# A change to a kernel

A Trainium2 kernel in Tile for eight cores. Each change is traced through the code before it is run; then its result is given, and at the end why.

## The inputs

From the reference program:

~~~python
D_MODEL = 1024
BATCH = 1
SEQ = 4096
DEPTH = 1
D_MIX = D_MODEL
POOL_WIDTH = D_MIX // 2
RWKV_WIDTH = D_MIX - POOL_WIDTH
POOL_WINDOWS = (2, 4, 8, 16)
POOL_GROUPS = len(POOL_WINDOWS)
POOL_GROUP_DIM = POOL_WIDTH // POOL_GROUPS
RWKV_HEAD_DIM = 64
RWKV_HEADS = RWKV_WIDTH // RWKV_HEAD_DIM
DECAY_LORA = 64
ICLR_LORA = 64
GN_EPS = 64e-5
NORM_EPS = 1e-6
OFF_POOL_V = 0
OFF_POOL_G = OFF_POOL_V + POOL_WIDTH
OFF_R = OFF_POOL_G + POOL_WIDTH
OFF_K = OFF_R + RWKV_WIDTH
OFF_V = OFF_K + RWKV_WIDTH
OFF_WD = OFF_V + RWKV_WIDTH
OFF_AD = OFF_WD + DECAY_LORA
OFF_RG = OFF_AD + ICLR_LORA
D_IN_PROJ = OFF_RG + RWKV_WIDTH
SHIFT_COLS = OFF_RG - OFF_R
kernel_name = "hymba_pool_rwkv7_hybrid"
_drawn_inputs = setup_float32
def setup_float32(seed: int = 0) -> dict:
    key = jax.random.key(0)
    ks = jax.random.split(key, 24)
    f = jnp.float32
    L = DEPTH
    nrm = lambda k, shp, sc: jax.random.normal(k, shp, f) * sc
    return {
        "x": jax.random.normal(ks[0], (BATCH, SEQ, D_MODEL), f),
        "c": jax.random.normal(ks[1], (BATCH, D_MODEL), f),
        "w_ada": nrm(ks[2], (L, D_MODEL, 3 * D_MODEL), D_MODEL ** -0.5),
        "b_ada": nrm(ks[3], (L, 3 * D_MODEL), 0.01),
        "norm_gain": 1.0 + nrm(ks[4], (L, D_MODEL), 0.05),
        "w_in": nrm(ks[5], (L, D_MODEL, D_IN_PROJ), D_MODEL ** -0.5),
        "pool_w": nrm(ks[6], (L, POOL_GROUPS, POOL_GROUP_DIM, POOL_GROUP_DIM), POOL_GROUP_DIM ** -0.5),
        "pool_scale": 1.0 + nrm(ks[7], (L, POOL_WIDTH), 0.1),
        "mu": jax.random.uniform(ks[8], (L, SHIFT_COLS), f),
        "w0": jax.random.uniform(ks[9], (L, RWKV_WIDTH), f, minval=-6.0, maxval=1.0),
        "w_lora_up": nrm(ks[10], (L, DECAY_LORA, RWKV_WIDTH), 0.1 * DECAY_LORA ** -0.5),
        "a0": nrm(ks[11], (L, RWKV_WIDTH), 0.1),
        "a_lora_up": nrm(ks[12], (L, ICLR_LORA, RWKV_WIDTH), 0.1 * ICLR_LORA ** -0.5),
        "k_k": 0.85 + nrm(ks[13], (L, RWKV_WIDTH), 0.05),
        "k_a": 1.0 + nrm(ks[14], (L, RWKV_WIDTH), 0.05),
        "r_k": nrm(ks[15], (L, RWKV_HEADS, RWKV_HEAD_DIM), 0.1),
        "lnx_w": 1.0 + nrm(ks[16], (L, RWKV_WIDTH), 0.05),
        "lnx_b": nrm(ks[17], (L, RWKV_WIDTH), 0.01),
        "w_out": nrm(ks[18], (L, D_MIX, D_MODEL), D_MIX ** -0.5),
        "final_gain": 1.0 + nrm(ks[19], (D_MODEL,), 0.05),
    }
def setup_float32(seed=0):
    import zlib
    import numpy as np
    out = dict(_drawn_inputs(seed))
    spreads = {}
    factors = {'b_ada': 4.5, 'w_lora_up': 8.0, 'a0': 3.273, 'lnx_w': 3.616, 'lnx_b': 27.007}
    for name, (base, spread) in spreads.items():
        noise = np.random.default_rng([zlib.crc32(name.encode()), seed]).standard_normal(out[name].shape)
        drawn = base * np.exp(spread * noise) if base else spread * noise
        out[name] = __import__('jax').numpy.asarray(drawn.astype(out[name].dtype))
    for name, factor in factors.items():
        out[name] = (out[name] * factor).astype(out[name].dtype)
    return out
def setup_inputs():
    return {k: jnp.asarray(v).astype(jnp.bfloat16) for k, v in setup_float32(0).items()}
~~~

## The kernel

This version passes the check below. Parts that the changes do not touch are left out, as marked.

~~~python
import contextlib
import math
import numpy as np
import ml_dtypes
from concourse import mybir
import concourse.bass as bass
from concourse.libnrt import CoreAddress, get_dma_mask_from_physical, logical_to_physical_core_id
BF = mybir.dt.bfloat16
F32 = mybir.dt.float32
AF = mybir.ActivationFunctionType
ALU = mybir.AluOpType
ET = mybir.EngineType
RG = [list(range(8))]
NS = 2
TG = 256
# ... lines 16 to 21 stand in the diff
    p = np.arange(128)
    cols = {}
    parts = []
    pos = 0
    def add(name, a):
        nonlocal pos
        a = np.asarray(a, np.float32).reshape(128, -1)
        cols[name] = (pos, pos + a.shape[1])
        parts.append(a)
        pos += a.shape[1]
    s = p[:, None]
    t = p[None, :]
    same = (s // 64) == (t // 64)
    add("ident", s == t)
    add("tin", same & (s <= t))
    add("tex", same & (s < t))
    add("blk", same)
    add("blkm", same / 64.0)
    add("cen", (s == t) - same / 64.0)
    sl = (p % 64)[:, None]
    c = np.arange(64)[None, :]
    add("i64", sl == c)
    add("mab", np.concatenate([-(sl < c).astype(np.float32), -(sl <= c).astype(np.float32)], 1))
    add("mak", np.concatenate([(sl < c), (sl <= c)], 1))
    add("m2", (sl % 2 == 0) & (c == sl + 1))
# ... lines 47 to 61 stand in the diff
            if i < len(x):
                x[i]()
            if i < len(y):
                y[i]()
def kernel(tc, ins, outs):
    nc = tc.nc
    V, A, G, T = nc.vector, nc.scalar, nc.gpsimd, nc.tensor
    cols, cst_np = _consts()
    cst_d = nc.inline_tensor(cst_np, name="cst_tab")
# ... lines 71 to 77 stand in the diff
        ps = es.enter_context(tc.psum_pool(name="ps", bufs=1))
        def S(name, shape, dt=BF, tag=None, bufs=1):
            return sb.tile(list(shape), dt, name=name, tag=tag or name, bufs=bufs)
        def pw_(name, shape=(128, 512), dt=F32):
            return ps.tile(list(shape), dt, tag="w", bufs=6, name=name)
        def pj_(name, shape=(128, 512), dt=F32):
# ... lines 84 to 98 stand in the diff
        pw = S("pw", [128, 4, 128])
        vrow = {}
        pos = 0
        for nm, n in (("c", 8), ("b_ada", 24), ("norm_gain", 8), ("mu", 13), ("a0", 4), ("k_k", 4), ("k_a", 4),
                      ("r_k", 4), ("lnx_w", 4), ("lnx_b", 4), ("pool_scale", 4)):
# ... lines 104 to 132 stand in the diff
            a, b = cols[n]
            return cst[:, a:b]
        ident = C("ident")
        i64 = C("i64")
        p18 = A.preload_act_table_set("silu_and_others")
        early = []
        def E(inst):
            tc.add_manual_dep(inst.ins, p18.ins.name, NOSYNC, reason="table set")
            early.append(inst.ins.name)
            return inst
        half = S("half", [128, 8], F32)
        G.memset(half[:], -0.5)
# ... lines 145 to 150 left out
        def vv(nm, i=0, n=1):
            return vt[:, vrow[nm] + i:vrow[nm] + i + n]
# ... lines 153 to 166 left out
        for a in range(4):
            E(A.activation(jk[:], xs[:, a, :], AF.Square, accum_out=ssq[:, a:a + 1]))
        E(A.activation(jk[0:32, :], xh, AF.Square, accum_out=ssq[0:32, 4:5]))
        rstd = S("rstd", [128, 5], F32)
        V.tensor_scalar(rstd[:], ssq[:], 1.0 / 1024, 1e-6, ALU.mult, ALU.add)
        G.tensor_tensor(rstd[:], rstd[:], half[:, 0:5], ALU.pow)
        for a in range(4):
            V.tensor_scalar(xs[:, a, :], xs[:, a, :], rstd[:, a:a + 1], None, ALU.mult)
        V.tensor_scalar(xh, xh, rstd[0:32, 4:5], None, ALU.mult)
        mod = S("mod", [128, 24], F32)
        V.tensor_tensor(mod[:], mod_g[:].rearrange("p r f -> p (r f)"), vv("b_ada", 0, 24), ALU.add)
# ... lines 178 to 184 stand in the diff
            for a in range(4):
                T.transpose(tp[:, 32 + a * 128:32 + (a + 1) * 128], xs[:, a, k * 128:(k + 1) * 128], ident)
            for s in range(NS):
                for o, src in ((uT[s][:, k, 0:16], tp[:, 16 * s:16 * s + 16]),
                               (uT[s][:, k, 16:TG + 16], tp[:, 32 + s * TG:32 + (s + 1) * TG])):
                    if s == 1 and o.shape[-1] > 16:
# ... lines 191 to 197 stand in the diff
        V.tensor_scalar(oka[:], vv("k_a", 0, 4), -1.0, 1.0, ALU.mult, ALU.add)
        ha0 = S("ha0", [128, 4], F32)
        V.tensor_scalar(ha0[:], vv("a0", 0, 4), 0.5, None, ALU.mult)
        brk = S("brk", [128, 4, 128])
        for i in range(4):
            V.tensor_scalar(brk[:, i, :], C("blk"), vv("r_k", i), None, ALU.mult)
        eps12 = S("eps12", [128, 2], F32)
        G.memset(eps12[:, 0:1], 1e-12)
        G.memset(eps12[:, 1:2], 64e-5)
        def proj(s, colbase, halo):
# ... lines 208 to 214 stand in the diff
            return main
        def shift(s, i, out, mtile):
            main = proj(s, 1024 + i * 128, 1)
            A.activation(mtile, main[:, 0:TG], AF.Copy, scale=vv("mu", i))
            V.scalar_tensor_tensor(out, main[:, 1:TG + 1], omu[:, i:i + 1], mtile, ALU.mult, ALU.add)
        lw, aa, sg = [], [], []
        th = S("th", [65, TG], tag="th")
        G.memset(th[64:65, :], 1.0)
        for s in range(NS):
# ... lines 224 to 226 left out
            E(A.activation(th[0:64, :], wa[0:64, :], AF.Tanh))
            lws = S(f"lw{s}", [128, NT, 512])
            for a in range(NT):
                z = pw_("z")
                mm(z[:], th[:, a * 128:(a + 1) * 128], wup[:])
                zt = S("zt", [128, 512], F32, tag="f32")
                E(A.activation(zt[:], z[:], AF.Tanh, scale=0.5))
                G.tensor_scalar(lws[:, a, :], zt[:], 0.5, 0.5, ALU.mult, ALU.add)
            aas = S(f"aa{s}", [128, 4, TG])
            for cp in range(2):
                aps = pw_("aps")
                for ci in range(2):
                    ct = cp * 2 + ci
                    mm(aps[:, ci * TG:(ci + 1) * TG], aup[64:128, ct * 128:(ct + 1) * 128], wa[64:128, :])
                    E(A.activation(aas[:, ct, :], aps[:, ci * TG:(ci + 1) * TG], AF.Tanh, bias=ha0[:, ct:ct + 1], scale=0.5))
                G.tensor_scalar(aas[:, cp * 2:cp * 2 + 2, :], aas[:, cp * 2:cp * 2 + 2, :], 0.5, 0.5, ALU.mult, ALU.add)
            sgs = S(f"sg{s}", [128, 8, TG])
# ... lines 244 to 249 stand in the diff
        p6 = A.preload_act_table_set("natural_log_exp_and_others")
        for n in early:
            tc.add_manual_dep(p6.ins, n, NOSYNC, reason="table set")
# ... lines 253 to 260 stand in the diff
        dg = S("dg", [128, 4, 128], tag="f32")
        def fold_gate():
            for h in range(2):
                gp = pw_("gp")
                for k in range(4):
                    kk_ = h * 4 + k
                    V.tensor_scalar(dg[:, k, :], ident, mod[:, 16 + kk_:17 + kk_], None, ALU.mult)
                    mm(gp[:, k * 128:(k + 1) * 128], onesb[:], dg[:, k, :])
# ... lines 269 to 274 stand in the diff
        ev = S("ev", [128, 9, 4, 128])
        G.memset(ev[:, 0], 0.0)
        class Seg:
            pass
        def channel_pair(q_, cp):
# ... lines 280 to 294 stand in the diff
            ssp = pw_("ssp", (128, 2, TG))
            mm(ssp[:], C("blk"), sq[:])
            lns = tmp("lns", F32, tag="f32")
            L(A.activation(lns[:], ssp[:], AF.Ln, bias=eps12[:, 0:1]))
            rs = tmp("rs")
            L(A.activation(rs[:], lns[:], AF.Exp, scale=-0.5))
            cin = pw_("cin", (128, 2, TG))
            cex = pw_("cex", (128, 2, TG))
            for ci in range(2):
                sl = slice((cp * 2 + ci) * 128, (cp * 2 + ci) * 128 + 128)
                for t in range(NT):
                    ts = slice(t * 128, (t + 1) * 128)
                    mm(cin[:, ci, ts], lw[s][:, t, sl], C("tin"))
                    mm(cex[:, ci, ts], lw[s][:, t, sl], C("tex"))
            ein, eex, en = tmp("ein"), tmp("eex"), tmp("en_", tag="en")
            L(A.activation(ein[:], cin[:], AF.Exp, scale=-CDEC))
            L(A.activation(en[:], cin[:], AF.Exp, scale=CDEC))
            L(A.activation(eex[:], cex[:], AF.Exp, scale=-CDEC))
            V.tensor_copy(q_.DT[:, cs, :], ein[:].rearrange("p a (c s) -> p a c s", s=64)[:, :, :, 63])
            kk, t1, bb = tmp("kk"), tmp("t1"), tmp("bb")
            for ci in range(2):
                ct = cp * 2 + ci
                V.scalar_tensor_tensor(kk[:, ci, :], k[:, ci, :], vv("k_k", ct), rs[:, ci, :], ALU.mult, ALU.mult)
# ... lines 318 to 329 stand in the diff
            bps = pw_("bps", (128, 2, TG))
            for ci in range(2):
                mm(bps[:, ci, :], brk[:, cp * 2 + ci, :], rk[:, ci, :])
# ... lines 333 to 339 stand in the diff
                for ci in range(2):
                    for t in range(NT):
                        T.transpose(tp[:, (ci * 2 + t) * 128:(ci * 2 + t + 1) * 128], src[:, ci, t * 128:(t + 1) * 128], ident)
                view = tp[:].rearrange("p (u c) -> p u c", c=64)
                if neg:
                    A.activation(dst, view, AF.Copy, scale=-1.0)
                else:
                    V.tensor_copy(dst, view)
            for src, k0, msk in ((bt, 0, "mab"), (kt, 2, "mak")):
                banks = [pw_("abk", (128, 2, NT, 2, 64)) for _ in range(2)]
                for ci in range(2):
                    for t in range(NT):
                        for q in range(2):
                            for p in range(2):
                                c0 = t * 128 + q * 64
# ... lines 355 to 360 left out
        def inverse(q_):
            AB = q_.AB
            XT = S("XT", [128, 16, 64], tag="XT")
# ... lines 364 to 370 left out
            for b in LEVELS:
# ... lines 372 to 374 left out
                def mk(bank, lhs, rhs, side, u, q, uo, start=True):
                    def f():
                        h = slice(q * 64, q * 64 + 64)
                        rv = rhs[h, u, :].rearrange("x (n h b) -> x n h b", h=2, b=b)[:, :, side, :]
# ... lines 379 to 406 left out
        def solve(q_):
            AB, RHS, XT, btm, ktm, vtm = q_.AB, q_.RHS, q_.XT, q_.btm, q_.ktm, q_.vtm
# ... lines 409 to 442 left out
            for q in range(2):
                A.copy(Pm[:, :, :, q, :], pb[q][:])
            lb = [pw_("lb", (128, 4, NT, 64)) for _ in range(2)]
            for ct, t, p, u, o in units():
                for q in range(2):
                    mm(lb[q][o, ct, t, :], btm[Hq[q], u, :], ZQ[Hq[q], u, 64:128], True, False)
                for q in range(2):
                    mm(lb[q][o, ct, t, :], ktm[Hq[q], u, :], vtm[Hq[q], u, :], False, True)
            for q in range(2):
                A.copy(Lm[:, :, :, q, :], lb[q][:])
            gb = [pw_("gb", (128, 4, NT, 64)) for _ in range(2)]
            for ct, t, p, u, o in units():
                for q in range(2):
                    mm(gb[q][o, ct, t, :], ZQ[Hq[q], u, 0:64], AB[Hq[q], 1, u, :])
# ... lines 457 to 465 stand in the diff
            q_.YQ = YQ
            yb = [pw_("yb", (128, 4, NT, 64)) for _ in range(2)]
            for ct in range(4):
                for t in range(NT):
                    for p in range(2):
                        u = ct * 4 + t * 2 + p
                        o = slice(p * 64, p * 64 + 64)
                        for i in range(2):
                            for q in range(2):
                                h = slice(q * 64, q * 64 + 64)
                                if i == 0:
                                    mm(yb[q][o, ct, t, :], ZQ[h, u, 64:128], AB[h, 1, u, :], True, False)
                                else:
                                    mm(yb[q][o, ct, t, :], vtm[h, u, :], AB[h, 3, u, :], False, True)
            for q in range(2):
                A.copy(YQ[:].rearrange("x c (t q s) -> x c t q s", q=2, s=64)[:, :, :, q, :], yb[q][:])
        def scan(q_):
            ST = S("ST", [128, 5, 4, 128], tag="ST")
            q_.ST = ST
            G.memset(ST[:, 0, :, 64:128], 0.0)
            V.tensor_copy(ST[:, 0, :, 0:64], i64.unsqueeze(1).to_broadcast([128, 4, 64]))
            for c in range(4):
                t, q = divmod(c, 2)
                bk = [pw_("sc", (128, 2, 128)) for _ in range(2)]
                def mk(j, ci, p, i):
                    def f():
                        h = slice(p * 64, p * 64 + 64)
                        ct = j * 2 + ci
                        if i == 0:
                            mm(bk[j][h, ci, :], q_.Pm[h, ct, t, q, :], ST[h, c, ct, :], True, False)
                        else:
                            mm(bk[j][h, ci, 64:128], i64[h], q_.Lm[h, ct, t, q, :], False, True)
                    return f
                Z = [[[mk(j, ci, p, i) for ci in range(2) for i in range(2)] for p in range(2)] for j in range(2)]
# ... lines 500 to 506 stand in the diff
                def mkt(ci, p):
                    def f():
                        h = slice(p * 64, p * 64 + 64)
                        T.transpose(tb[ci][h, :], ST[h, 4, j * 2 + ci, 0:64], i64[h])
                    return f
                zig([mkt(0, 0)], [mkt(0, 1)], [mkt(1, 0)], [mkt(1, 1)])
                for ci in range(2):
                    V.tensor_copy(snd[:, j * 2 + ci, 0:64], tb[ci][:])
            V.tensor_copy(snd[:, :, 64:128], ST[:, 4, :, 64:128])
        def exchange(q_):
            if q_.s:
                V.tensor_copy(ev[:, 0, :, 64:128], ev[:, 8, :, 64:128])
            ev8 = ev[:, 1:9]
            with tc.collective(replica_groups=RG, shared_outs=[ev8], sems=1) as cc:
                (recv,) = cc.sems
                cc.remote_dma_broadcast_einops(ev8.rearrange("p r c n -> p r (c n)"), q_.snd[:].rearrange("p c n -> p (c n)"),
                                               remote_sem=recv, repeat="R p f -> S p R f")
                cc.wait_inc(recv, 16, acquire=[ev8])
        def hmat(q_):
            HT = S("HT", [128, 4, TG], tag="XT")
            q_.HT = HT
            hb = [pw_("hb", (128, 2, TG)) for _ in range(2)]
            def mk(j, ci, c, p):
                def f():
                    h = slice(p * 64, p * 64 + 64)
                    ct = j * 2 + ci
                    mm(hb[j][h, ci, c * 64:c * 64 + 64], q_.ST[h, c, ct, 0:64], q_.GT[h, ct, c * 64:c * 64 + 64])
                return f
            Z = [[[mk(j, ci, c, p) for ci in range(2) for c in range(4)] for p in range(2)] for j in range(2)]
            zig(Z[0][0], Z[0][1], Z[1][0], Z[1][1])
            for j in range(2):
                A.copy(HT[:, j * 2:j * 2 + 2, :], hb[j][:])
        def pool_branch(q_):
# ... lines 540 to 567 stand in the diff
                bk = [pw_("pfx", (128, 2, 64)) for _ in range(2)]
                def mk(j, ci, p):
                    def f():
                        h = slice(p * 64, p * 64 + 64)
                        ct = j * 2 + ci
                        mm(bk[j][h, ci, :], ev[h, r + 1, ct, 0:64], ev[h, r, ct, 64:128])
                    return f
                Z = [[[mk(j, ci, p) for ci in range(2)] for p in range(2)] for j in range(2)]
                if r or s:
                    zig(Z[0][0], Z[0][1], Z[1][0], Z[1][1])
                    for j in range(2):
                        o = ev[:, r + 1, j * 2:j * 2 + 2, 64:128]
                        V.tensor_tensor(o, bk[j][:], o, ALU.add)
# ... lines 581 to 633 stand in the diff
                V.tensor_scalar(fs[:, 2:3], fs[:, 2:3], 1.0 / 1024, 1e-6, ALU.mult, ALU.add)
                G.tensor_tensor(fs[:, 3:4], fs[:, 2:3], half[:, 0:1], ALU.pow)
                for h in range(2):
                    hs = slice(h * 512, h * 512 + 512)
                    V.scalar_tensor_tensor(xo[:, a, hs], hps[h][:], fs[:, 3:4], fg[:, hs], ALU.mult, ALU.mult)
        def gather(q_):
            s = q_.s
            xo = q_.xo
            with tc.collective(replica_groups=RG, shared_outs=[gat[s]], sems=NT, stream=f"out{s}") as cc:
                for arm in tc.SwitchCoreId([ET.Pool], n=128):
                    r = arm.logical % 8
                    p0 = logical_to_physical_core_id(arm.logical - r, 0)
                    t0 = CoreAddress.from_physical(p0)
                    if r:
                        m = get_dma_mask_from_physical(arm.pa.phys, p0)
                        for a in range(NT):
                            cc.remote_dma(gat[s, r - 1, :, a, :], xo[:, a, :], remote_sem=cc.sems[a], pid=t0.pnc, routing_id=t0.rid, dma_engine_mask=m)
                    else:
                        n = sum(bin(get_dma_mask_from_physical(logical_to_physical_core_id(arm.logical + i, 0), p0)).count("1") for i in range(1, 8))
                        cc.wait_entry_barrier(synchronizes=[gat[s]])
                        for a in range(NT):
                            cc.wait_inc(cc.sems[a], n, acquire=[gat[s, :, :, a, :]])
            ov = outs[0][0].rearrange("(s r a p) d -> s p r a d", s=NS, r=8, p=128)
            with tc.If(pid == 0):
                for a in range(NT):
                    D.dma_start(out=ov[s, :, 0, a, :], in_=xo[:, a, :])
                    D.dma_start(out=ov[s, :, 1:8, a, :], in_=gat[s, :, :, a, :].rearrange("r p d -> p r d"))
# ... lines 661 to 691 stand in the diff
~~~

## The check

Each version is built for the chip and then run in the instruction-level simulator with its race detector on. The run must end, and the outputs must be finite and agree with the reference within bounds. A version can fail by a data race, a semaphore race, a deadlock, NaN or inf, wrong values, a read of memory that it has not written, or a refusal by the build. The simulator fills memory that was never written with NaN and refuses most reads of bytes that still belong to an earlier tile. Tile gives a tile its slot at its first write; tiles of one tag take their slots in the order in which the code first writes them, while other ready work may be reordered; a deadlock over slots is found when the kernel is built.

## Change 1, to the kernel above

~~~diff
--- before.py
+++ after.py
@@ -16,6 +16,7 @@
 NT = 2
 CDEC = math.exp(-0.5)
 LEVELS = (2, 4, 8, 16, 32)
+DBL = ("kk", "t1", "bb", "ein")
 def input_shard_spec():
     return {"w_ada": (None, None, ("core_a", "core_b", "hbm"))}
 def _consts():
@@ -47,15 +48,26 @@
     for b in LEVELS:
         lc = (np.arange(32)[None, :] // b) * 2 * b + np.arange(32)[None, :] % b
         add(f"mp{b}", (sl // (2 * b) == lc // (2 * b)) & ((sl // b) % 2 == 1))
+    ti = np.arange(128)[None, :]
+    for g, win in enumerate((2, 4, 8, 16)):
+        add(f"bm{g}", ((s <= ti) & (s > ti - win)) / win - (s == ti))
+    bx = np.zeros((4, 128, 128), np.float32)
+    for g, win in enumerate((2, 4, 8, 16)):
+        bx[g] = np.where(s >= 96, (s - 128 > ti - win) / win, 0.0)
+        bx[g, :16] = ((s - 16 > ti - win) / win)[:16]
+    for g in range(4):
+        add(f"bx{g}", bx[g])
     return cols, np.concatenate(parts, 1).astype(ml_dtypes.bfloat16)
 def _core_table():
-    tab = np.zeros((8, 128, 65), np.float32)
+    tab = np.zeros((8, 128, 513), np.float32)
+    i = np.arange(128)
     for r in range(8):
-        tab[r, :, 0] = 0.0 if r == 0 else 1.0
+        tab[r, :, 512] = 0.0 if r == 0 else 1.0
         for g, win in enumerate((2, 4, 8, 16)):
-            tt = np.arange(16)
-            tab[r, :, 1 + 16 * g:17 + 16 * g] = np.maximum(win / (tt + 1.0), 1.0) if r == 0 else 1.0
-    return tab
+            cnt = np.minimum(i + 1, win) if r == 0 else np.full(128, win)
+            m = ((i[:, None] <= i[None, :]) & (i[:, None] > i[None, :] - win)) / cnt[None, :]
+            tab[r, :, g * 128:(g + 1) * 128] = m - np.eye(128)
+    return tab.astype(ml_dtypes.bfloat16)
 def zig(a0, a1, b0, b1):
     for x, y in ((a0, b1), (a1, b0)):
         for i in range(max(len(x), len(y))):
@@ -71,7 +83,7 @@
     ctab_d = nc.inline_tensor(_core_table(), name="core_tab")
     gat = nc.dram_tensor("gat", [NS, 7, 128, NT, 1024], BF)
     def mm(o, l, r, start=True, stop=True):
-        T.matmul(o, lhsT=l, rhs=r, start=start, stop=stop, skip_group_check=True)
+        return T.matmul(o, lhsT=l, rhs=r, start=start, stop=stop, skip_group_check=True)
     NOSYNC = mybir.DependencyInfo(mybir.DependencyClass.NoSync, mybir.DependencyReason.DATA)
     with contextlib.ExitStack() as es:
         sb = es.enter_context(tc.sbuf_pool(name="sb", bufs=1))
@@ -84,15 +96,16 @@
             return ps.tile(list(shape), dt, tag="pj", bufs=2, name=name)
         pid = nc.sync.partition_id()
         D = nc.sync
-        pre = S("pre", [128, 8192], tag="wout")
+        pre = S("pre", [128, 8192], tag="pre")
         xs = pre[:, 0:4096].rearrange("p (a d) -> p a d", d=1024)
         wada = pre[:, 4096:7168].rearrange("p (k n) -> p k n", n=384)
         xh = pre[0:32, 7168:8192]
         cst = S("cst", [128, cst_np.shape[1]])
-        ctab = S("ctab", [128, 65], F32)
+        ctab = S("ctab", [128, 513])
         vr = S("vr", [96, 128])
         W1 = S("W1", [128, 8, 1664])
-        W2 = S("W2", [128, 8, 1536])
+        W2 = S("W2", [128, 8, 1024], tag="W2")
+        W3 = S("W3", [128, 8, 512])
         fg = S("fg", [128, 1024])
         wup = S("wup", [65, 512])
         aup = S("aup", [128, 512])
@@ -104,29 +117,31 @@
             vrow[nm] = pos
             src = ins[nm]
             src = src[0, :] if nm != "r_k" else src[0].rearrange("h n -> (h n)")
-            G.dma_start(out=vr[pos:pos + n, :], in_=src.rearrange("(a b) -> a b", b=128))
+            (A if nm in ("c", "b_ada", "norm_gain") else G).dma_start(out=vr[pos:pos + n, :], in_=src.rearrange("(a b) -> a b", b=128))
             pos += n
         NV = pos
-        D.dma_start(out=xs[:, 0:2, :], in_=ins["x"][0, bass.ds(pid * TG, TG), :].rearrange("(a p) d -> p a d", p=128))
+        D.dma_start(out=wada, in_=ins["w_ada"][0].rearrange("(k p) n -> p k n", p=128))
         D.dma_start(out=cst[:], in_=cst_d[:, :])
-        D.dma_start(out=xs[:, 2:4, :], in_=ins["x"][0, bass.ds(pid * TG + 2048, TG), :].rearrange("(a p) d -> p a d", p=128))
+        for sg_ in range(2):
+            for a in range(2):
+                D.dma_start(out=xs[:, sg_ * 2 + a, :], in_=ins["x"][0, bass.ds(pid * TG + (sg_ * 2048 + a * 128), 128), :])
         D.dma_start(out=xh[0:16, :], in_=ins["x"][0, bass.ds((pid * TG + 4080) % 4096, 16), :])
         D.dma_start(out=xh[16:32, :], in_=ins["x"][0, bass.ds(pid * TG + 2032, 16), :])
-        D.dma_start(out=wada, in_=ins["w_ada"][0].rearrange("(k p) n -> p k n", p=128))
-        D.dma_start(out=ctab[:], in_=ctab_d[bass.ds(pid, 1)].rearrange("o p f -> p (o f)"))
         w_in = ins["w_in"][0].rearrange("(k p) n -> p k n", p=128)
-        def ldw(dst, c0, c1, o):
-            D.dma_start(out=dst[:, :, o:o + c1 - c0], in_=w_in[:, :, c0:c1])
-        ldw(W1, 2560, 2688, 1536)
+        def ldw(dst, c0, c1, o, ks=2):
+            for k in range(0, 8, ks):
+                D.dma_start(out=dst[:, k:k + ks, o:o + c1 - c0], in_=w_in[:, k:k + ks, c0:c1])
+        ldw(W1, 2560, 2688, 1536, 4)
         D.dma_start(out=wup[0:64, :], in_=ins["w_lora_up"][0])
         D.dma_start(out=wup[64:65, :], in_=ins["w0"][:, :])
         D.dma_start(out=aup[64:128, :], in_=ins["a_lora_up"][0])
-        ldw(W2, 2688, 3200, 1024)
-        ldw(W2, 512, 1024, 512)
+        D.dma_start(out=ctab[:], in_=ctab_d[bass.ds(pid, 1)].rearrange("o p f -> p (o f)"))
+        ldw(W2, 2688, 3200, 512)
+        ldw(W2, 512, 1024, 0)
         for cp in range(2):
-            for i in range(3):
-                ldw(W1, 1024 + i * 512 + cp * 256, 1024 + i * 512 + cp * 256 + 256, i * 512 + cp * 256)
-        ldw(W2, 0, 512, 0)
+            for i in (1, 0, 2):
+                ldw(W1, 1024 + i * 512 + cp * 256, 1024 + i * 512 + cp * 256 + 256, i * 512 + cp * 256, 4)
+        ldw(W3, 0, 512, 0)
         D.dma_start(out=pw[:], in_=ins["pool_w"][0].rearrange("g i o -> i g o"))
         D.dma_start(out=fg[:], in_=ins["final_gain"][:].partition_broadcast(128))
         def C(n):
@@ -178,7 +193,8 @@
         s1 = S("s1", [128, 8], F32)
         V.scalar_tensor_tensor(s1[:], mod[:, 8:16], 1.0, vv("norm_gain", 0, 8), ALU.add, ALU.mult)
         uT = [S(f"uT{s}", [128, 8, TG + 16]) for s in range(NS)]
-        hm = ctab[:, 0:1]
+        hm = S("hm", [128, 1], F32)
+        V.tensor_copy(hm[:], ctab[:, 512:513])
         for k in range(8):
             tp = pw_("tp", (128, 544), BF)
             T.transpose(tp[:, 0:32], xh[:, k * 128:(k + 1) * 128], ident[0:32, 0:32])
@@ -191,7 +207,7 @@
                         E(A.activation(o, src, AF.Identity, bias=mod[:, k:k + 1], scale=s1[:, k:k + 1]))
                     else:
                         V.tensor_scalar(o, src, s1[:, k:k + 1], mod[:, k:k + 1], ALU.mult, ALU.add)
-        V.tensor_scalar(uT[0][:, :, 0:16], uT[0][:, :, 0:16], hm, None, ALU.mult)
+        V.tensor_scalar(uT[0][:, :, 0:16], uT[0][:, :, 0:16], hm[:], None, ALU.mult)
         omu = S("omu", [128, 13], F32)
         V.tensor_scalar(omu[:], vv("mu", 0, 13), -1.0, 1.0, ALU.mult, ALU.add)
         oka = S("oka", [128, 4], F32)
@@ -208,7 +224,7 @@
             if 1024 <= colbase < 2688:
                 W, cb = W1, colbase - 1024
             else:
-                W, cb = W2, colbase if colbase < 1024 else colbase - 1664
+                W, cb = W2, colbase - 512 if colbase < 1024 else colbase - 2176
             main = pj_("pj", (128, TG + halo))
             for k in range(8):
                 mm(main[:], W[:, k, cb:cb + 128], uT[s][:, k, 16 - halo:TG + 16], k == 0, k == 7)
@@ -244,6 +260,8 @@
             for i in range(8):
                 gate = proj(s, (2688 + i * 128) if i < 4 else (512 + (i - 4) * 128), 0)
                 E(A.activation(sgs[:, i, :], gate[:], AF.Silu))
+                if i >= 4:
+                    V.tensor_scalar(sgs[:, i, :], sgs[:, i, :], vv("pool_scale", i - 4), None, ALU.mult)
             lw.append(lws)
             aa.append(aas)
             sg.append(sgs)
@@ -253,8 +271,9 @@
         def L(inst):
             tc.add_manual_dep(inst.ins, p6.ins.name, NOSYNC, reason="table set")
             return inst
-        wout = S("wout", [128, 8, 1024])
-        D.dma_start(out=wout[:], in_=ins["w_out"][0].rearrange("(a p) n -> p a n", p=128))
+        wout = S("wout", [128, 8, 1024], tag="W2")
+        for k in range(0, 8, 2):
+            D.dma_start(out=wout[:, k:k + 2, :], in_=ins["w_out"][0, k * 128:(k + 2) * 128, :].rearrange("(a p) n -> p a n", p=128))
         gbc = S("gbc", [128, 1024], tag="jk")
         onesb = S("onesb", [128, 128])
         G.memset(onesb[:], 1.0)
@@ -269,6 +288,8 @@
                 V.tensor_copy(gbc[:, h * 512:(h + 1) * 512], gp[:])
             for k in range(8):
                 G.tensor_tensor(wout[:, k, :], wout[:, k, :], gbc[:], ALU.mult)
+        fold_gate()
+        ABt = S("ABt", [128, NS, 4, 16, 64], tag="pre")
         PPt = S("PPt", [128, 5, 16, 64])
         G.memset(PPt[:], 0.0)
         PP = {b: PPt[:, i] for i, b in enumerate(LEVELS)}
@@ -280,15 +301,15 @@
             s = q_.s
             cs = slice(cp * 2, cp * 2 + 2)
             us = slice(cp * 8, cp * 8 + 8)
-            rkv = S("rkv", [128, 3, 2, TG], tag="rkv")
-            for i in range(3):
+            rkv = S("rkv", [128, 3, 2, TG], tag="rkv", bufs=2)
+            for i in (1, 0, 2):
                 for ci in range(2):
                     m = S("m", [128, TG], tag="m", bufs=2)
                     shift(s, 4 * i + cp * 2 + ci, rkv[:, i, ci, :], m[:])
             r, k, v = rkv[:, 0], rkv[:, 1], rkv[:, 2]
             a = aa[s][:, cs, :]
             def tmp(nm, dt=BF, tag=None):
-                return S(nm, [128, 2, TG], dt, tag=tag or nm)
+                return S(nm, [128, 2, TG], dt, tag=tag or nm, bufs=2 if (tag or nm) in DBL else 1)
             sq = tmp("sq", tag="en")
             for ci in range(2):
                 L(A.activation(sq[:, ci, :], k[:, ci, :], AF.Square, scale=vv("k_k", cp * 2 + ci)))
@@ -318,12 +339,12 @@
                 V.tensor_scalar(t1[:, ci, :], a[:, ci, :], vv("k_a", ct), oka[:, ct:ct + 1], ALU.mult, ALU.add)
             V.tensor_tensor(t1[:], k, t1[:], ALU.mult)
             V.tensor_tensor(bb[:], kk[:], a, ALU.mult)
-            AR = S("AR", [128, 2, 2, TG], tag="AR")
+            AR = S("AR", [128, 2, 2, TG], tag="AR", bufs=3)
+            q_.AR.append(AR)
             V.tensor_tensor(AR[:, 0], kk[:], eex[:], ALU.mult)
             V.tensor_tensor(AR[:, 1], r, ein[:], ALU.mult)
-            G.tensor_copy(q_.RR[:, cs, :], AR[:, 1])
             rk = tmp("rk", tag="kk")
-            G.tensor_tensor(rk[:], r, t1[:], ALU.mult)
+            V.tensor_tensor(rk[:], r, t1[:], ALU.mult)
             bt, kt = bb, t1
             V.tensor_tensor(bt[:], bb[:], en[:], ALU.mult)
             V.tensor_tensor(kt[:], t1[:], en[:], ALU.mult)
@@ -333,7 +354,8 @@
             V.tensor_tensor(q_.bon[:, cs, :], bps[:], v, ALU.mult)
             for ci in range(2):
                 ct = cp * 2 + ci
-                V.tensor_scalar(q_.bon[:, ct, :], q_.bon[:, ct, :], vv("lnx_b", ct), None, ALU.add)
+                V.scalar_tensor_tensor(q_.bon[:, ct, :], q_.bon[:, ct, :], vv("lnx_b", ct), sg[s][:, ct, :], ALU.add, ALU.mult)
+                V.tensor_scalar(sg[s][:, ct, :], sg[s][:, ct, :], vv("lnx_w", ct), None, ALU.mult)
             for src, dst, neg in ((AR[:, 0], q_.RHS[:, us, 0:64], False), (bt[:], q_.btm[:, us, :], True),
                                   (kt[:], q_.ktm[:, us, :], False), (v, q_.vtm[:, us, :], False)):
                 tp = pw_("tpk", (128, 512), BF)
@@ -457,9 +479,10 @@
             GT = S("GT", [128, 4, TG], tag="GT")
             q_.GT = GT
             for q in range(2):
-                gv = GT[:].rearrange("x c (t q s) -> x c t q s", q=2, s=64)[:, :, :, q, :]
-                rv = q_.RR[:].rearrange("x c (t q s) -> x c t q s", q=2, s=64)[:, :, :, q, :]
-                V.tensor_tensor(gv, gb[q][:], rv, ALU.add)
+                for cp in range(2):
+                    gv = GT[:, cp * 2:cp * 2 + 2, :].rearrange("x c (t q s) -> x c t q s", q=2, s=64)[:, :, :, q, :]
+                    rv = q_.AR[cp][:, 1].rearrange("x c (t q s) -> x c t q s", q=2, s=64)[:, :, :, q, :]
+                    V.tensor_tensor(gv, gb[q][:, cp * 2:cp * 2 + 2], rv, ALU.add)
         def yloc(q_):
             AB, vtm, ZQ = q_.AB, q_.vtm, q_.ZQ
             YQ = S("YQ", [128, 4, TG], tag="Pm")
@@ -500,7 +523,7 @@
                 zig(Z[0][0], Z[0][1], Z[1][0], Z[1][1])
                 for j in range(2):
                     V.tensor_tensor(ST[:, c + 1, j * 2:j * 2 + 2, :], bk[j][:], q_.DT[:, j * 2:j * 2 + 2, c:c + 1].to_broadcast([128, 2, 128]), ALU.mult)
-            snd = S("snd", [128, 4, 128], tag="snd")
+            snd = S("snd", [128, 4, 128], tag="dT")
             q_.snd = snd
             for j in range(2):
                 tb = [pw_("tcore", (128, 64), BF) for _ in range(2)]
@@ -540,28 +563,33 @@
             s = q_.s
             yTp = S("yTp", [128, 4, TG], tag="yTp")
             q_.yTp = yTp
-            for gi in range(4):
-                win = 2 << gi
-                pv = S("pv", [128, TG + 16], F32, tag="pv")
-                sAB = [S("sA", [128, TG + 16], F32, tag="sA"), S("sB", [128, TG + 16], F32, tag="sB")]
-                main = proj(s, gi * 128, 16)
-                A.activation(pv[:], main[:], AF.Copy)
-                cur = pv
-                sh = 1
-                lo = 0
-                for i in range(gi + 1):
-                    d = sAB[i % 2]
-                    lo += sh
-                    G.tensor_tensor(d[:, lo:], cur[:, lo:], cur[:, lo - sh:TG + 16 - sh], ALU.add)
-                    cur = d
-                    sh *= 2
-                if s == 0:
-                    G.tensor_tensor(cur[:, 16:32], cur[:, 16:32], ctab[:, 1 + 16 * gi:17 + 16 * gi], ALU.mult)
-                dd = S("dd", [128, TG], tag="dd")
-                V.scalar_tensor_tensor(dd[:], cur[:, 16:], 1.0 / win, pv[:, 16:], ALU.mult, ALU.subtract)
-                yp = pj_("yp", (128, TG))
-                mm(yp[:], pw[:, gi, :], dd[:])
-                V.scalar_tensor_tensor(yTp[:, gi, :], yp[:], vv("pool_scale", gi), sg[s][:, 4 + gi, :], ALU.mult, ALU.mult)
+            pvt = S("pvt", [128, NT, 512], tag="pvt")
+            ph = S("ph", [16, 512], tag="ph")
+            hps = pj_("php", (16, 512))
+            for k in range(8):
+                mm(hps[:], uT[s][:, k, 0:16], W3[:, k, :], k == 0, k == 7)
+            A.copy(ph[:], hps[:])
+            for a in range(NT):
+                main = pj_("pvp")
+                for k in range(8):
+                    mm(main[:], uT[s][:, k, 16 + a * 128:16 + (a + 1) * 128], W3[:, k, :], k == 0, k == 7)
+                A.copy(pvt[:, a, :], main[:])
+            for gp in range(2):
+                db = pw_("db", (128, 2, TG))
+                for gi in range(2):
+                    g = gp * 2 + gi
+                    cs = slice(g * 128, (g + 1) * 128)
+                    first = ctab[:, g * 128:(g + 1) * 128] if s == 0 else C(f"bm{g}")
+                    mm(db[:, gi, 0:128], pvt[:, 0, cs], first, True, False)
+                    mm(db[:, gi, 0:128], ph[0:16, cs], C(f"bx{g}")[0:16], False, True)
+                    mm(db[:, gi, 128:256], pvt[:, 1, cs], C(f"bm{g}"), True, False)
+                    mm(db[:, gi, 128:256], pvt[96:128, 0, cs], C(f"bx{g}")[96:128], False, True)
+                dT = S("dT", [128, 2, TG], tag="dT")
+                A.copy(dT[:], db[:])
+                yp = pw_("yp", (128, 2, TG))
+                for gi in range(2):
+                    mm(yp[:, gi, :], pw[:, gp * 2 + gi, :], dT[:, gi, :])
+                V.tensor_tensor(yTp[:, gp * 2:gp * 2 + 2, :], yp[:], sg[s][:, 4 + gp * 2:6 + gp * 2, :], ALU.mult)
         def finish_seg(q_):
             s = q_.s
             for r in range(8):
@@ -581,53 +609,62 @@
                 if s and r == 6:
                     break
             sin = S("sin", [128, 4, 64], tag="sin")
-            V.tensor_copy(sin[:], ev[:, bass.ds(nc.vector.partition_id(), 1), :, 64:128].rearrange("p o c n -> p (o c) n"))
+            sin_i = V.tensor_copy(sin[:], ev[:, bass.ds(nc.vector.partition_id(), 1), :, 64:128].rearrange("p o c n -> p (o c) n"))
             yTr = S("yTr", [128, 4, TG], tag="yTr")
-            yb = [pw_("yfin", (128, 2, TG)) for _ in range(2)]
-            for j in range(2):
-                mm(yb[j][:], ident, q_.YQ[:, j * 2:j * 2 + 2, :], True, False)
-            def mky(j, p):
-                h = slice(p * 64, p * 64 + 64)
-                fs = []
-                for ci in range(2):
-                    ct = j * 2 + ci
-                    fs.append(lambda ct=ct, ci=ci: mm(yb[j][h, ci, :], sin[h, ct, :], q_.HT[h, ct, :], False, True))
-                    for c in range(4):
-                        fs.append(lambda ct=ct, ci=ci, c=c: mm(yb[j][h, ci, c * 64:c * 64 + 64], q_.ST[h, c, ct, 64:128],
-                                                               q_.GT[h, ct, c * 64:c * 64 + 64], False, True))
-                return fs
-            zig(mky(0, 0), mky(0, 1), mky(1, 0), mky(1, 1))
-            for j in range(2):
-                cs = slice(j * 2, j * 2 + 2)
+            xo = q_.xo
+            for a in range(NT):
+                ts = slice(a * 128, a * 128 + 128)
                 def tmp(nm, dt=BF, tag=None):
-                    return S(nm, [128, 2, TG], dt, tag=tag or nm)
+                    return S(nm, [128, 4, 128], dt, tag=tag or nm, bufs=2)
+                yb = [pw_("yfin", (128, 2, 128)) for _ in range(2)]
+                for j in range(2):
+                    i0 = mm(yb[j][:], ident, q_.YQ[:, j * 2:j * 2 + 2, ts], True, False)
+                    tc.add_manual_dep(i0.ins, sin_i.ins.name, NOSYNC, reason="late bank")
+                def mky(j, p):
+                    h = slice(p * 64, p * 64 + 64)
+                    fs = []
+                    for ci in range(2):
+                        ct = j * 2 + ci
+                        fs.append(lambda ct=ct, ci=ci: mm(yb[j][h, ci, :], sin[h, ct, :], q_.HT[h, ct, ts], False, True))
+                        for q in range(2):
+                            c = a * 2 + q
+                            fs.append(lambda ct=ct, ci=ci, c=c, q=q: mm(yb[j][h, ci, q * 64:q * 64 + 64], q_.ST[h, c, ct, 64:128],
+                                                                        q_.GT[h, ct, c * 64:c * 64 + 64], False, True))
+                    return fs
+                zig(mky(0, 0), mky(0, 1), mky(1, 0), mky(1, 1))
                 y = tmp("y")
-                A.copy(y[:], yb[j][:])
-                yc = pw_("yc", (128, 2, TG))
+                A.copy(y[:, 0:2], yb[0][:])
+                V.tensor_copy(y[:, 2:4], yb[1][:])
+                yc = pw_("yc", (128, 4, 128))
                 mm(yc[:], C("cen"), y[:])
                 sq = tmp("ysq", tag="yrr")
                 A.activation(sq[:], yc[:], AF.Square)
-                vp = pw_("vp", (128, 2, TG))
+                vp = pw_("vp", (128, 4, 128))
                 mm(vp[:], C("blkm"), sq[:])
-                ln = tmp("yln", F32, tag="f32")
+                ln = S("yln", [128, 4, 128], F32, tag="f32")
                 L(A.activation(ln[:], vp[:], AF.Ln, bias=eps12[:, 1:2]))
-                rr = tmp("yrr", tag="yrr")
+                rr = tmp("yrr")
                 L(A.activation(rr[:], ln[:], AF.Exp, scale=-0.5))
                 t1 = tmp("yt1", tag="y")
                 V.tensor_tensor(t1[:], yc[:], rr[:], ALU.mult)
-                for ci in range(2):
-                    ct = j * 2 + ci
-                    V.scalar_tensor_tensor(t1[:, ci, :], t1[:, ci, :], vv("lnx_w", ct), q_.bon[:, ct, :], ALU.mult, ALU.add)
-                V.tensor_tensor(yTr[:, cs, :], t1[:], sg[s][:, cs, :], ALU.mult)
-            xo = q_.xo
-            for a in range(NT):
-                hps = [pj_("h_ps") for _ in range(2)]
+                V.tensor_tensor(t1[:], t1[:], sg[s][:, 0:4, ts], ALU.mult)
+                V.tensor_tensor(yTr[:, :, ts], t1[:], q_.bon[:, :, ts], ALU.add)
+                hps = [(pw_ if s and a else pj_)("h_ps") for _ in range(2)]
                 fs = S("fs", [128, 4], F32, tag="fs", bufs=2)
+                def early_part(h):
+                    hs = slice(h * 512, h * 512 + 512)
+                    for k in range(4):
+                        mm(hps[h][:], q_.yTp[:, k, ts], wout[:, k, hs], s == 1 and k == 0, False)
+                    mm(hps[h][:], ident, xo[:, a, hs], False, s == 0)
+                if s:
+                    for h in range(2):
+                        early_part(h)
                 for h in range(2):
                     hs = slice(h * 512, h * 512 + 512)
-                    mm(hps[h][:], ident, xo[:, a, hs], True, False)
-                    for k in range(8):
-                        mm(hps[h][:], (q_.yTp if k < 4 else yTr)[:, k % 4, a * 128:(a + 1) * 128], wout[:, k, hs], False, k == 7)
+                    for k in range(4):
+                        mm(hps[h][:], yTr[:, k, ts], wout[:, 4 + k, hs], s == 0 and k == 0, s == 1 and k == 3)
+                    if s == 0:
+                        early_part(h)
                     j2 = S("j2", [128, 512], tag="jk")
                     A.activation(j2[:], hps[h][:], AF.Square, accum_out=fs[:, h:h + 1])
                 V.tensor_tensor(fs[:, 2:3], fs[:, 0:1], fs[:, 1:2], ALU.add)
@@ -661,31 +698,40 @@
         def new_seg(s):
             q_ = Seg()
             q_.s = s
-            q_.RR = S("RR", [128, 4, TG], tag="RR", bufs=2)
+            q_.AR = []
             q_.bon = S("bon", [128, 4, TG], tag="bon", bufs=2)
             q_.DT = S("DT", [128, 4, 4], F32, tag="DT", bufs=2)
-            q_.AB = S("AB", [128, 4, 16, 64], tag="AB")
+            q_.AB = ABt[:, s]
             q_.RHS = S("RHS", [128, 16, 128], tag="RHS")
             q_.btm = S("btm", [128, 16, 64], tag="btm", bufs=2)
-            q_.ktm = S("ktm", [128, 16, 64], tag="ktm", bufs=2)
+            q_.ktm = S("ktm", [128, 16, 64], tag="ktm")
             q_.vtm = S("vtm", [128, 16, 64], tag="vtm", bufs=2)
             return q_
-        segs = []
-        for s in range(NS):
-            q_ = new_seg(s)
-            segs.append(q_)
-            channel_pair(q_, 0)
-            channel_pair(q_, 1)
-            if s == 0:
-                fold_gate()
-            inverse(q_)
-            solve(q_)
-            scan(q_)
-            exchange(q_)
+        def load_x(q_):
             q_.xo = S("xo", [128, NT, 1024], tag="xo", bufs=2)
-            D.dma_start(out=q_.xo[:], in_=ins["x"][0, bass.ds(pid * TG + s * 2048, TG), :].rearrange("(a p) d -> p a d", p=128))
-            yloc(q_)
-            hmat(q_)
-            pool_branch(q_)
-            finish_seg(q_)
-            gather(q_)
+            D.dma_start(out=q_.xo[:], in_=ins["x"][0, bass.ds(pid * TG + q_.s * 2048, TG), :].rearrange("(a p) d -> p a d", p=128))
+        q0, q1 = new_seg(0), new_seg(1)
+        load_x(q0)
+        load_x(q1)
+        channel_pair(q0, 0)
+        channel_pair(q0, 1)
+        inverse(q0)
+        solve(q0)
+        scan(q0)
+        exchange(q0)
+        yloc(q0)
+        hmat(q0)
+        pool_branch(q0)
+        channel_pair(q1, 0)
+        channel_pair(q1, 1)
+        finish_seg(q0)
+        gather(q0)
+        inverse(q1)
+        solve(q1)
+        scan(q1)
+        exchange(q1)
+        yloc(q1)
+        hmat(q1)
+        pool_branch(q1)
+        finish_seg(q1)
+        gather(q1)
~~~

### Trace

1. Hunks, in order. Constants: `DBL`; new columns `bm0..3`, `bx0..3`; `_core_table` becomes [8,128,513] bf16. `mm` returns its instruction. Tags: `pre` gets its own tag, `W2` shrinks to 1024 columns, `W3` is new. Loads are split and reordered, three go to the ACT queue. `hm` becomes a tile. `proj` column map changes. `pool_scale` is folded into `sgs`. `wout` takes tag "W2", `fold_gate()` moves up, `ABt` takes tag "pre". `channel_pair`: more buffers, `AR` bufs=3, `RR` gone, `sg` folded. `solve` reads `q_.AR`. `snd` takes tag "dT". Pool branch becomes matmuls. `finish_seg` loops over `a`. The driver interleaves the segments.

2. Constants. `bx[g]` for rows 96..127 tests `s - 128 > ti - win`: for win 16, t=0, rows 113..127 pass, 15 earlier tokens, and `bm` adds the diagonal token, so 16. Rows 0..15 use `s - 16`, so rows 1..15, again 15. Last trip t=15: no halo row passes. For r=0, `cnt` is min(i+1, win), and the halo of `uT[0]` is multiplied by `hm`=0, so the halo adds nothing. The mean minus the token is the old `dd`. Powers of two are exact in bf16, and column 512 holds 0 or 1, also exact.

3. Column map. Gate i=0 has colbase 2688, cb 512; i=3 has 3072, cb 896; pool gate 512 gives 0, 896 gives 384. The loads put 2688..3200 at 512 and 512..1024 at 0. They agree. `W3` holds columns 0..512 and is read only by `pool_branch`. `ldw` with ks=2 covers k 0,2,4,6; with 4 covers 0,4. The x loads cover a = 0..3 with the same rows as before.

4. Does `wout` overwrite live `W2`? Both are 8×1024 bf16, 16 KiB. The last read of `W2` is the gate projection of s=1, above the first `wout` write in code. `fold_gate` follows the wout loads and reads `mod`, `onesb` and `ident`, all written by then. No cycle: the gate projections need loads issued before the wout loads on the sync queue.

5. `ABt` on "pre": 2·4·16·64 = 8192 elements, equal to `pre`. Readers of `xs`, `xh` and `wada` come long before. `q_.AB = ABt[:, s]` has the indices the old tile had. The lines that fill it from `abk` are left out; each segment has its own half.

6. Slots under the new order. AR trips: q0 cp0, q0 cp1, q1 cp0 fill three; q1 cp1 needs the first, whose last printed read is the GT add in `solve(q0)`, earlier in code. `ktm` and `RHS` have one buffer: q1 first writes them in `channel_pair(q1,0)`, after `solve(q0)` and `yloc(q0)`. `vtm`, `btm`, `bon` and `DT` have two. `HT` of q0 holds tag "XT" until `finish_seg(q0)`; `inverse(q1)` follows. `ST`, `GT` and `YQ` are rewritten by `solve(q1)`, `scan(q1)` or later, also after. No slot waits for work behind it.

7. GT: `gb[q][:, cp*2:cp*2+2]` is [128,2,2,64]; `q_.AR[cp][:, 1]` rearranged is the same. It is r·ein, the value that `RR` copied. One PSUM input and one SBUF input, legal.

8. Fold of the gate. Old: (t1·lnx_w + bon + lnx_b)·sg. New: bon' = (bon + lnx_b)·sg, then sg' = sg·lnx_w, result t1·sg' + bon'. Equal. Each `ct` is scaled once per segment; the in-place overwrite of `sg` follows its read in code and on VectorE. Pool gates are channels 4..7, scaled once by `pool_scale`, and `yTp` no longer applies it.

9. Pool matmuls. `hps` is [16,512], `pvp` [128,512], each one bank of "pj". `db` is 2×256 fp32, one bank. Could the second `start` destroy an open group? Order per gi: 0:128 start then add, 128:256 start then add. The Trainium skill's PSUM page says first_mm clears bits over the bank, not data; every group is closed before the next start.

10. Row tiles in that bank: K=128, K=16 at partition 0, K=128, K=32 at 96, then K=128 again. The same page warns of different row tiles in one bank at once. The K=16 and K=32 tiles are separated by a full-array matmul, which shares rows with each, so no two concurrent disjoint row tiles meet. Both operands of the short matmuls start at the same partition, 0 or 96. Lhs 128 columns, rhs 128 columns: shapes agree.

11. `finish_seg`: `yb[j]` is [128,2,128]; ident start, then for a=1 chunks c=2,3 at q·64. The zig order keeps the old pairing of halves and banks. `yc` and `vp` are 4×128 fp32, exactly one bank. VectorE's `t1` takes one PSUM input. `y`/`t1` share a tag of two, as do `ysq`/`yrr`.

12. Output accumulation. s=0: yTr k=0 starts, then `early_part` with start False and stop on ident. s=1: yTp k=0 starts, ident, then yTr to k=3. Weights 0..3 go with yTp and 4..7 with yTr. The two h groups are in separate banks. For s=1, a=1 the "w" order is yb, yb, yc, vp, h, h: six live at most, and none of the first four waits on h. The "late bank" dependencies follow code order.

13. `snd` on "dT": `dT` in `pool_branch(q0)` reuses the bytes that the remote broadcast reads. Is the send finished? `q_.snd` is an operand of an instruction traced by Tile, and a slot release depends on all accessors. The send's completion bookkeeping is inside the collective and not printed. The old single-buffer `snd` relied on the same release for its second segment.

14. `ev`: `exchange(q1)` still comes after `finish_seg(q0)`, with the same shared_outs declaration. `xo` has two buffers; the ident read precedes the final write of each row block.

15. Space: saved W2/wout/AB 8 KiB, RR 4, ktm 2, pool temporaries about 4; added AR 4, rkv 3, DBL 4, pvt/ph 3, tables 3, y/yrr 2. Net growth is about 1 KiB; the full total cannot be formed from the printed lines.

16. No fault follows. The riskiest new access is the `dT` write over `snd`, closed as far as printed by the slot release that depends on the broadcast's read. The mixed-height matmuls in `db` come next, closed by the full-array matmul between them. The forecast is a pass.

Verdict before the run: it passes the check (chance of passing: 77 in 100).

### Result

The version failed with a data race.

~~~text
concourse.bass_interp.WorkerRaceCondition: Worker process crashed during simulation: 1 (exit code 1), 2 (exit code 1), 3 (exit code 1), 4 (exit code 1), 5 (exit code 1), 6 (exit code 1), 7 (exit code 1), 8 (exit code 1)
Worker 1 raised bass_rust.PsumBankConflict: PSUM bank conflict (core 0): PE WRITE(db_1971) and the earlier PE WRITE(db_1971) both use PSUM bank 2, partitions 0-31, and nothing orders them: the earlier instruction is PE instruction #2758 and engine PE is only synchronized with PE instructions through #2560. PSUM collision: two Tensor Engine matmuls from different row tiles (stationary operands at SBUF partitions 0 and 96, tiling mode 32x128) write the same PSUM bank quadrant (partitions 0-127 and 0-127) without ordering. The PE array runs different row tiles of one tiling mode concurrently; on  [cut]
Prior Instruction I-1973 :  PE Matmult out=[dt.float32@db_1971_set:[[512, 128], [1, 128]]] in=[dt.bfloat16@cst_103_set+1824:[[2336, 16], [1, 128]], dt.bfloat16@ph_1940_set:[[512, 16], [1, 128]]] start_tensor_calc=False stop_tensor_calc=True tile_size=(32, 128) tile_position=(0, 0) ldweights=False  layer=timed_kernel
Current Instruction I-1975 :  PE Matmult out=[dt.float32@db_1971_set+128:[[512, 128], [1, 128]]] in=[dt.bfloat16@cst_103_set+226080:[[2336, 32], [1, 128]], dt.bfloat16@pvt_1939_set+98304:[[1024, 32], [1, 128]]] start_tensor_calc=False stop_tensor_calc=True tile_size=(32, 128) tile_position=(96, 0) ldweights=False  layer=timed_kernel
Prior Instruction Traceback:
File "kernel.py", line 724, in kernel
pool_branch(q0)
File "kernel.py", line 584, in pool_branch
mm(db[:, gi, 0:128], ph[0:16, cs], C(f"bx{g}")[0:16], False, True)
File "kernel.py", line 86, in mm
return T.matmul(o, lhsT=l, rhs=r, start=start, stop=stop, skip_group_check=True)
~~~

## Trying a fix

The message names two writes to `db` with `gi` 0, in bank 2. The earlier, I-1973 (#2758), takes 16 rows of `ph` at partition 0; the current one, I-1975, takes `pvt[96:128, 0, cs]`: 226080 is 96·2336 + 1824 and 98304 is 96·1024. Both run in tiling mode 32x128, as row tiles 0 and 96, and write all 128 output partitions. PE is synchronized only through #2560. Step 10 counted the full-array matmul between them as an order, but for the detector it gives none; the text about concurrency is cut. The change's short `ph` matmul created the pair, which recurs for all four groups and both segments. A repair must leave one short row tile per bank. Zero rows below the halo make `ph` a full-height operand, reuse its reserved bytes and leave the tables alone.

~~~diff
--- before.py
+++ after.py
@@ -565,9 +565,10 @@
             q_.yTp = yTp
             pvt = S("pvt", [128, NT, 512], tag="pvt")
-            ph = S("ph", [16, 512], tag="ph")
+            ph = S("ph", [128, 512], tag="ph")
+            V.memset(ph[:], 0.0)
             hps = pj_("php", (16, 512))
             for k in range(8):
                 mm(hps[:], uT[s][:, k, 0:16], W3[:, k, :], k == 0, k == 7)
-            A.copy(ph[:], hps[:])
+            A.copy(ph[0:16, :], hps[:])
             for a in range(NT):
                 main = pj_("pvp")
@@ -582,5 +583,5 @@
                     first = ctab[:, g * 128:(g + 1) * 128] if s == 0 else C(f"bm{g}")
                     mm(db[:, gi, 0:128], pvt[:, 0, cs], first, True, False)
-                    mm(db[:, gi, 0:128], ph[0:16, cs], C(f"bx{g}")[0:16], False, True)
+                    mm(db[:, gi, 0:128], ph[:, cs], C(f"bx{g}"), False, True)
                     mm(db[:, gi, 128:256], pvt[:, 1, cs], C(f"bm{g}"), True, False)
                     mm(db[:, gi, 128:256], pvt[96:128, 0, cs], C(f"bx{g}")[96:128], False, True)
~~~

Each `db` bank then sees full-array matmuls and the one row tile at 96, so no two different row tiles of one mode meet. Rows 16 to 127 of `ph` are zero, so the nonzero rows 113 to 127 of `bx3` add nothing. The tile still takes 1 KiB per partition. The open risks are the detector's view of row tile 96 beside full-array writes, and a later fault in `finish_seg` or around the `snd` bytes that this one hid. Chance of passing: 77 in 100.

The patched version passed the check.

The run confirms that no conflicting pair is left in `db` and that sums and space hold; it was not made on a chip. The patch cures the fault, giving up the 16-row matmul and adding a memset per segment. "A repair must leave one short row tile per bank" is too strong: a wait between the two would also order them.

## Why change 1 failed

The deciding rule is in the Trainium skill's PSUM page: different row tiles may not access one bank at the same time, and software has to synchronize them. TensorE's queue order alone is not that synchronization. Before the change `pool_branch` was safe because its sums ran on the Pool engine and its one matmul on `pw` used all 128 rows.

On a chip the page reports a collision for row tiles that run concurrently. Whether a full-height matmul between them already prevents the overlap was not run on a chip.

The trace in hindsight. Step 10 went wrong. It found both row tiles and cited the warning, then closed with "separated by a full-array matmul, which shares rows with each, so no two concurrent disjoint row tiles meet". The cited page asks software to ensure synchronization, and no printed line puts a wait between the two writes. The operands alone, `ph[0:16, cs]` and `pvt[96:128, 0, cs]` into one `db`, showed the fault before the run. Step 16 repeated the closing as settled.

Step 9 asked only about has_written bits; its answer holds but does not touch the collision. Step 2 left a gap: "Powers of two are exact in bf16" does not cover the table of r=0, where `cnt` also takes values such as 3 and 5, whose reciprocals bf16 rounds; the patched version keeps that table and passed, so it was not the fault. Step 13 raised the reuse of `dT` over `snd` and closed it; the patched version keeps those lines too, so no fault is shown there. The recount of step 15 gives about 17.7 KiB saved against 18.75 KiB added, which agrees with its 1 KiB.

To carry over. When a change adds short-height matmuls whose operands start at different partitions, treat two different row tiles of one tiling mode that write the same PSUM bank and the same 32-partition quadrant as unordered unless a wait or an explicit drain stands between them; a full-height matmul in the queue did not count as one for the detector.
